# A change to a kernel

A Trainium2 kernel in raw Bass. Each change is traced through the code before it is run; then its result is given, and at the end why.

## The inputs

From the reference program:

~~~python
D_MODEL = 1024
BATCH = 1
SEQ = 256
DEPTH = 1
CHUNK = 64
MIX_WIDTH = D_MODEL
HGRN_WIDTH = MIX_WIDTH // 2
HGRN_HEAD_DIM = 128
HGRN_HEADS = HGRN_WIDTH // HGRN_HEAD_DIM
POOL_WIDTH = MIX_WIDTH - HGRN_WIDTH
POOL_WINDOWS = (2, 4, 8, 16)
N_POOL_GROUPS = len(POOL_WINDOWS)
POOL_GW = POOL_WIDTH // N_POOL_GROUPS
IN_COLS = 4 * HGRN_WIDTH + POOL_WIDTH
N_EXPERTS = 32
TOP_K = 4
D_FF = D_MODEL
SWIGLU_LIMIT = 7.0
SWIGLU_ALPHA = 1.702
EXPERT_BLOCK = 256
NORM_EPS = 1e-6
kernel_name = 'hybrid_hgrn2_pool_moe'
_drawn_inputs = setup_inputs
def setup_inputs(seed: int = 0) -> dict:
    key = jax.random.key(seed)
    ks = jax.random.split(key, 20)
    def nrm(k, shape, scale):
        return jax.random.normal(k, shape, jnp.float32) * scale
    return {
        'x': nrm(ks[0], (BATCH, SEQ, D_MODEL), 1.0),
        'norm1_g': 1.0 + nrm(ks[1], (DEPTH, D_MODEL), 0.02),
        'w_in': nrm(ks[2], (DEPTH, D_MODEL, IN_COLS), D_MODEL ** -0.5),
        'hgrn_lb': nrm(ks[3], (DEPTH + 1, HGRN_WIDTH), 0.5),
        'hgrn_norm_g': 1.0 + nrm(ks[4], (DEPTH, HGRN_HEAD_DIM), 0.02),
        'pool_w': nrm(ks[5], (DEPTH, N_POOL_GROUPS, POOL_GW, POOL_GW), POOL_GW ** -0.5),
        'pool_scale': 1.0 + nrm(ks[6], (DEPTH, POOL_WIDTH), 0.02),
        'w_out': nrm(ks[7], (DEPTH, MIX_WIDTH, D_MODEL), MIX_WIDTH ** -0.5),
        'norm2_g': 1.0 + nrm(ks[8], (DEPTH, D_MODEL), 0.02),
        'router_w': nrm(ks[9], (DEPTH, D_MODEL, N_EXPERTS), D_MODEL ** -0.5),
        'router_b': nrm(ks[10], (DEPTH, N_EXPERTS), 0.01),
        'w_gate': nrm(ks[11], (DEPTH, N_EXPERTS, D_MODEL, D_FF), D_MODEL ** -0.5),
        'b_gate': nrm(ks[12], (DEPTH, N_EXPERTS, D_FF), 0.01),
        'w_up': nrm(ks[13], (DEPTH, N_EXPERTS, D_MODEL, D_FF), D_MODEL ** -0.5),
        'b_up': nrm(ks[14], (DEPTH, N_EXPERTS, D_FF), 0.01),
        'w_down': nrm(ks[15], (DEPTH, N_EXPERTS, D_FF, D_MODEL), D_FF ** -0.5),
        'b_down': nrm(ks[16], (DEPTH, N_EXPERTS, D_MODEL), 0.01),
        'norm_f_g': 1.0 + nrm(ks[17], (D_MODEL,), 0.02),
    }
def setup_inputs(seed=0):
    import zlib
    import numpy as np
    out = dict(_drawn_inputs(seed))
    spreads = {}
    factors = {'b_gate': 8.0, 'b_up': 21.642, 'b_down': 8.0, 'norm_f_g': 8.307}
    for name, (base, spread) in spreads.items():
        noise = np.random.default_rng([zlib.crc32(name.encode()), seed]).standard_normal(out[name].shape)
        drawn = base * np.exp(spread * noise) if base else spread * noise
        out[name] = __import__('jax').numpy.asarray(drawn.astype(out[name].dtype))
    for name, factor in factors.items():
        out[name] = (out[name] * factor).astype(out[name].dtype)
    return out
~~~

## The kernel

This version passes the check below. Parts that the changes do not touch are left out, as marked.

~~~python
from contextlib import ExitStack
import numpy as np
import concourse.bass as bass
from concourse import mybir
ALU = mybir.AluOpType
ACT = mybir.ActivationFunctionType
AX = mybir.AxisListType
F32 = mybir.dt.float32
I32 = mybir.dt.int32
U32 = mybir.dt.uint32
P = 128
D = 1024
SEQ = 256
T = SEQ // P
KC = D // P
HALF = 512
NH = D // HALF
HEADS = 4
CHUNK = 64
LEVELS = (128, 64, 32, 16, 8, 4, 2, 1)
SMALL = 32
WINDOWS = (2, 4, 8, 16)
E = 32
TOPK = 4
SLOTS = 64
PASSES = SEQ // SLOTS
PAIRS = E // 2
BODIES = PAIRS // 2
ROWS = 2
RING = 16
QUARTERS = KC // ROWS
CPP = 3 * QUARTERS * 2
FRONT = 14
AHEAD = 1
LIMIT = 7.0
ALPHA = 1.702
EPS = 1e-6
TAB = PASSES * E + 2
def layer_constants():
    t = np.arange(P)
    parts = {
# ... lines 42 to 44 left out
        "slot": np.tile(np.arange(SLOTS), (P, 1)),
        "expert": np.tile(np.arange(E), (P, 1)),
# ... lines 47 to 52 left out
    parts["short"] = np.tile(np.concatenate([n / np.minimum(np.arange(1, w + 1), n) for n in WINDOWS]), (P, 1))
    at, cols = {}, 0
    for k, a in parts.items():
        at[k] = (cols, a.shape[1])
        cols += a.shape[1]
    return np.concatenate([a.astype(np.float32) for a in parts.values()], 1), at
def hybrid_hgrn2_pool_moe(nc, A, out):
    _, const_at = layer_constants()
# ... lines 61 to 64 left out
    with ExitStack() as ctx:
        sems = {}
        def sem(name):
            if name not in sems:
                sems[name] = ctx.enter_context(nc.semaphore(name))
            return sems[name]
        def sb(name, shape, dt=F32):
            return ctx.enter_context(nc.sbuf_tensor(name, shape, dt))
        bank = [ctx.enter_context(nc.psum_tensor(f"bank{i}", [P, HALF], F32)) for i in range(8)]
        ring = sb("ring", [P, RING, ROWS, D])
        x = sb("x", [P, T, D])
        hn = sb("hn", [P, T, D])
        consts = sb("consts", [P, sum(n for _, n in const_at.values())])
        work = sb("work", [P, 13056])
        which_rows = sb("which", [3 * E, 2, P])
        at = [0]
        def view(n):
            at[0] += n
            return work[:, at[0] - n:at[0]]
        hT = view(KC * SEQ).rearrange("p (c t) -> p c t", c=KC)
        vv = view(T * HALF).rearrange("p (t n) -> p t n", t=T)
        scT = view(HEADS * T * P).rearrange("p (a t) -> p a t", t=P)
        scX = view(HEADS * P).rearrange("p (h t) -> p h t", t=P)
# ... lines 88 to 96 left out
        sigg = lv[1].rearrange("p (t n) -> p t n", t=T)
        ocT = work[:, at[0] - 2048:at[0]].rearrange("p (c t) -> p c t", c=KC)
        uu = hn[:, 0, :].rearrange("p (g t) -> p g t", g=HEADS)
        cs = hn[:, 1, :].rearrange("p (g t) -> p g t", g=HEADS)
        at[0] = 0
        xsT = [view(KC * P).rearrange("p (c s) -> p c s", c=KC) for _ in range(2)]
        bias = view(D)
        at[0] = 2048 + 4096
        gt, sg, up, yy, spare = (view(D) for _ in range(5))
        actT = view(D).rearrange("p (c s) -> p c s", c=KC)
        gtT = view(T * P)
        pick = view(T * P).rearrange("p (t s) -> p t s", t=T)
        pickg = view(T * P).rearrange("p (t s) -> p t s", t=T)
        parts = work[:, 5120:5120 + T * P].rearrange("p (t s) -> p t s", t=T)
        assert at[0] <= 13056
        which = which_rows[:]
        def small(name, n, dt=F32):
            return sb(name, [P, n], dt)
        g1, g2 = small("g1", KC), small("g2", KC)
        lbr = sb("lbr", [P, 2, HEADS])
        lb, oml = small("lb", HEADS), small("oml", HEADS)
        pool_w = sb("pool_w_sb", [P, HEADS, P])
        pool_s, hnorm = small("pool_s", HEADS), small("hnorm", 1)
        router = sb("router", [P, KC, E])
        rbias = small("rbias", E)
        ss, ms, rstd, expo = small("ss", 8), small("ms", 8), small("rstd", 8), small("expo", 8)
        expo2 = small("expo2", 8)
        ssb, rstdb, rstdc = small("ssb", 4), small("rstdb", 2), small("rstdc", 2)
        ssc, msb, msc = small("ssc", 4), small("msb", 2), small("msc", 2)
        two = small("two", HEADS)
        logits = sb("logits", [P, T, E])
        top = sb("top", [P, T, 8])
        topi = sb("topi", [P, T, 8], U32)
        ntop, psum_, rps = small("ntop", T), small("psum_", T), small("rps", T)
        prob = sb("prob", [P, T, TOPK])
        hit = sb("hit", [P, T * TOPK, E])
        hitg = sb("hitg", [P, T * TOPK, E])
        chosen = sb("chosen", [P, T, E])
        posn = sb("posn", [P, T, E])
        table = sb("table", [P, 2 * T, TAB])
        cur = sb("cur", [P, 2 * T, 2])
        most = small("most", 1)
        flag = sb("flag", [P, 1], I32)
        def const(name):
            a, n = const_at[name]
            return consts[:, a:a + n]
        ident, before, ones, thrice = const("ident"), const("before"), const("ones"), const("thrice")
        slot_no, expert_no = const("slot"), const("expert")
        masks = const("masks").rearrange("p (l t) -> p l t", t=SMALL)
        short = const("short").rearrange("p (g t) -> p g t", g=len(WINDOWS))
        landed = [sem(f"landed{s}") for s in range(RING)]
        ring_read = sem("ring_read")
        def slot_of(i, j):
            return (FRONT + CPP * i + j) % RING
        def landed_at(n, i, j):
            turns = (FRONT + CPP * i + j) // RING + (slot_of(i, j) >= FRONT)
            return 16 * turns + n * (16 * 2 * CPP // RING)
        BACK = FRONT - RING + 1
        aside = ((19, (gt, sg)), (21, (up, yy)), (26, (actT.rearrange("p c s -> p (c s)"),
                                                       xsT[1].rearrange("p c s -> p (c s)"))),
                 (33, (work[:, 3072:4096], work[:, 4096:5120])), (40, (work[:, 5120:6144], spare)))
        def chunk(pair, j):
            w = A[("w_gate", "w_up", "w_down")[j // (2 * QUARTERS)]]
            c = ROWS * (j % (2 * QUARTERS) // 2)
            return w[0, pair * 2 + j % 2].rearrange("(c p) n -> p c n", p=P)[:, c:c + ROWS, :]
        def load_aside(eng, k):
            j, rows = aside[k]
            for c in range(ROWS):
                eng.dma_start(rows[c], chunk(j // CPP, j % CPP)[:, c, :]).then_inc(sem(f"aside_in{k}"), 16)
        def from_aside(eng, k):
            j, rows = aside[k]
            eng.wait_ge(sem(f"aside_in{k}"), 16 * ROWS)
            eng.wait_ge(ring_read, AHEAD + j + BACK)
            for c in range(ROWS):
                ins = eng.tensor_copy(ring[:, slot_of(0, j), c], rows[c])
            ins.then_inc(landed[slot_of(0, j)], 16)
        def aside_used(eng, k):
            j = aside[k][0]
            eng.wait_ge(landed[slot_of(0, j)], landed_at(0, 0, j))
        def w_out_half(s):
            return ring[:, 2 * s:2 * s + 2].rearrange("p s c n -> p (s c) n")
        def front_block(s):
            return ring[:, 2 * s:2 * s + 2].rearrange("p s c n -> p (s c n)").rearrange("p (c n) -> p c n", c=KC)
        def overflowed(eng):
            eng.wait_ge(sem("flag_ready"), 1)
            return eng.value_load(flag[0:1, 0:1], min_val=0, max_val=1)
        def product_done(eng, name, b, s):
            if b == 0:
                eng.wait_ge(sem(name), 1)
            else:
                eng.wait_ge(ring_read, AHEAD + 2 * s + 2)
        def lvl(b, half):
            return b.rearrange("p (n two h) -> p n two h", two=2, h=half)
        block = ctx.enter_context(nc.Block())
        @block.sync
        def _(sp):
            for t in range(T):
                sp.dma_start(x[:, t, :], x_dram[:, t, :]).then_inc(sem(f"x_in{t}"), 16)
            for s, col in enumerate((1, 0, 2, 4, 3)):
                if s:
                    sp.dma_start(front_block(s), w_in[:, :, col * HALF:(col + 1) * HALF]).then_inc(sem(f"front_in{s}"), 16)
                    continue
                for h in range(2):
                    r = slice(h * HALF // 2, (h + 1) * HALF // 2)
                    sp.dma_start(front_block(s)[:, :, r],
                                 w_in[:, :, col * HALF:(col + 1) * HALF][:, :, r]).then_inc(sem(f"front_in0_{h}"), 16)
            for s, h in ((5, 1), (6, 0)):
                sp.dma_start(w_out_half(s), w_out[:, 4 * h:4 * h + 4, :]).then_inc(sem(f"front_in{s}"), 16)
            first = [j for j, _ in aside]
            for j in range(2 * CPP):
                if j not in first:
                    if j + BACK > 0:
                        sp.wait_ge(ring_read, AHEAD + j + BACK)
                    sp.dma_start(ring[:, slot_of(0, j)], chunk(j // CPP, j % CPP)).then_inc(landed[slot_of(0, j)], 16)
            def load(n, i, pair):
                p = n * 2 + i
                for j in range(CPP):
                    w = A[("w_gate", "w_up", "w_down")[j // (2 * QUARTERS)]]
                    c = ROWS * (j % (2 * QUARTERS) // 2)
                    e = sp.snap(pair * 2 + j % 2)
                    src = w[0, e].rearrange("(c p) n -> p c n", p=P)[:, c:c + ROWS, :]
                    sp.wait_ge(ring_read, AHEAD + p * CPP + j + BACK)
                    sp.dma_start(ring[:, slot_of(i, j)], src).then_inc(landed[slot_of(i, j)], 16)
            with sp.Fori(1, BODIES) as n:
                for i in range(2):
                    load(n, i, n * 2 + i)
            over = overflowed(sp)
            with sp.If(over > 0):
                with sp.Fori(1, PASSES) as c:
                    with sp.Fori(0, BODIES) as n:
                        for i in range(2):
                            load(c * BODIES + n, i, n * 2 + i)
            for t in range(T):
                for nh in range(NH):
                    r = slice(nh * HALF, (nh + 1) * HALF)
                    sp.wait_ge(sem("out_ready"), T * t + nh + 1)
                    sp.dma_start(out_dram[:, t, r], x[:, t, r]).then_inc(sem("out_sent"), 16)
            sp.wait_ge(sem("out_sent"), 16 * T * NH)
        @block.gpsimd
        def _(pool):
            pool.memset(expo[:], -0.5).then_inc(sem("expo_set"), 1)
            pool.memset(scT, 0.0).then_inc(sem("scT_zero"), 1)
            pool.memset(lv[3], 1.0).then_inc(sem("resets"), 1)
            pool.wait_ge(sem("resets"), 1)
            pool.memset(lv[3].rearrange("p (n c) -> p n c", c=CHUNK)[:, :, 0:1], 0.0).then_inc(sem("resets"), 1)
            pool.memset(table[:], -1.0).then_inc(sem("table_set"), 1)
            pool.wait_ge(sem("expo_set"), 1)
            def rsqrt(o, i, n, name):
                for t in range(T):
                    pool.wait_ge(sem(f"{name}_mean"), t + 1)
                    pool.tensor_tensor(o[:, n * t:n * (t + 1)], i[:, n * t:n * (t + 1)], expo[:, 0:n],
                                       ALU.pow).then_inc(sem(f"{name}_rstd"), 1)
            rsqrt(rstd, ms, 1, "norm1")
            rsqrt(rstd, ms, HEADS, "head")
            rsqrt(rstdb, msb, 1, "norm2")
            for k in range(1, len(aside)):
                from_aside(pool, k)
            rsqrt(rstdc, msc, 1, "normf")
        @block.scalar
        def _(act):
            def dma(dst, src, name):
                act.dma_start(dst, src, allow_slow_non_contiguous=True).then_inc(sem(name), 16)
            act.wait_ge(sem("expo_set"), 1)
            act.activation(expo2[:], expo[:], ACT.Square).then_inc(sem("squared"), 1)
            dma(consts[:, 0:P], A["consts"][:, 0:P], "ident_in")
            dma(g1[:], A["norm1_g"][0].rearrange("(c p) -> p c", p=P), "g1_in")
            for r in range(2):
                dma(lbr[:, r, :], A["hgrn_lb"][r].rearrange("(c p) -> p c", p=P), "lb_in")
# ... lines 265 to 276 left out
            for b in range(2):
                product_done(act, "f_done", b, 0)
                act.activation(fs[:, b * HALF:(b + 1) * HALF], bank[4 + b][:], ACT.Sigmoid).then_inc(sem("f_sig"), 1)
            act.wait_ge(sem("k_ready"), 1)
            act.activation(fs, fs, ACT.Ln).then_inc(sem("logf_ready"), 1)
            for b in range(2):
                product_done(act, "q_done", b, 1)
                act.activation(lv[0][:, b * HALF:(b + 1) * HALF], bank[6 + b][:], ACT.Sigmoid).then_inc(sem("q_sig"), 1)
            def level_exp(n):
                act.wait_ge(sem("diff_ready"), n + 1)
                act.activation(lv[n % 4], lv[n % 4], ACT.Exp).then_inc(sem("decay_ready"), 1)
# ... lines 288 to 317 left out
            for h in range(HEADS):
                act.wait_ge(sem("oT_done"), h // 2 + 1)
                act.activation(ocT[:, h, :], bank[4 + h // 2][:, h % 2 * SEQ:(h % 2 + 1) * SEQ], ACT.Copy,
                               scale=hnorm[:, 0:1]).then_inc(sem("heads_ready"), 1)
            for m, name in enumerate(("b_gate", "b_up", "b_down")):
                dma(bias[m * E:(m + 1) * E, :], A[name][0], "bias_in")
            dma(bias[3 * E:3 * E + 1, :], A["norm_f_g"].rearrange("(o d) -> o d", o=1), "normf_in")
            for k in (0, 1, 3):
                load_aside(act, k)
            for q in range(T * NH):
                act.wait_ge(sem("mixed"), q + 1)
                r = slice(q % NH * HALF, (q % NH + 1) * HALF)
                act.activation(hn[:, q // NH, r], x[:, q // NH, r], ACT.Square,
                               accum_out=ssb[:, q:q + 1]).then_inc(sem("norm2_sum"), 1)
                if q % NH:
                    t = q // NH
                    act.wait_ge(sem("norm2_rstd"), t + 1)
                    act.activation(hn[:, t, :], x[:, t, :], ACT.Copy, scale=rstdb[:, t:t + 1]).then_inc(sem("rows_ready"), 1)
# ... lines 336 to 344 left out
            def pair_steps(n, i, pair):
                p = n * 2 + i
                act.wait_ge(sem("gt_ready"), p * 2 + 2)
                act.wait_ge(sem("gated"), AHEAD + p)
                act.activation(sg, gt, ACT.Sigmoid, scale=ALPHA).then_inc(sem("sg_ready"), 1)
                aside_used(act, 2)
                act.wait_ge(sem("combined"), AHEAD + p * 4)
                act.wait_ge(sem("gtT_done"), p + 1)
                act.copy(gtT, bank[0][:, 0:T * P]).then_inc(sem("gtT_ready"), 1)
                for h in range(2):
                    act.wait_ge(sem("actT_done"), p * 2 + h + 1)
                    act.copy(actT[:, 4 * h:4 * h + 4, :], bank[h][:].rearrange("p (c s) -> p c s", c=4)).then_inc(sem("actT_ready"), 1)
                act.wait_ge(sem("half_done"), p * 3 + 3)
                act.copy(yy[:, 0:HALF], bank[4][:]).then_inc(sem("y0_ready"), 1)
            over = overflowed(act)
            with act.Fori(0, BODIES) as n:
                for i in range(2):
                    pair_steps(n, i, n * 2 + i)
            with act.If(over > 0):
                with act.Fori(1, PASSES) as c:
                    with act.Fori(0, BODIES) as n:
                        for i in range(2):
                            pair_steps(c * BODIES + n, i, n * 2 + i)
                act.wait_ge(sem("added"), AHEAD + PASSES * PAIRS * 4)
            for q in range(T * NH):
                act.wait_ge(sem("added"), AHEAD + PAIRS * 4 - T * NH + q + 1)
                t, r = q % T, slice(q // T * HALF, (q // T + 1) * HALF)
                act.activation((gt, sg)[t][:, r], x[:, t, r], ACT.Square,
                               accum_out=ssc[:, NH * t + q // T:NH * t + q // T + 1]).then_inc(sem("normf_sum"), 1)
        @block.tensor
        def _(pe):
            def mm(o, l, r, first, last):
                return pe.matmul(o, l, r, start=first, stop=last)
            def turn(rows, t, h, b0, name):
                for c in range(4):
                    ins = pe.transpose(bank[b0 + 2 * t + h][:, c * P:(c + 1) * P],
                                       rows[:, t, (4 * h + c) * P:(4 * h + c + 1) * P], ident)
                    if c == 2 and b0 == 0 and t == 0 and h == 0:
                        ins.then_inc(ring_read, AHEAD)
                ins.then_inc(sem(name), 1)
            def keep_clock(n, b, operand):
                for _ in range(n):
                    mm(bank[b][:, 0:P], operand, operand, True, True)
# ... lines 388 to 390 left out
            for h in range(2):
                for t in range(T):
                    pe.wait_ge(sem("hn_ready"), t + 1)
                    turn(hn, t, h, 0, "hT_done")
            def columns_first(s, b0, name, between=None):
                w = front_block(s)
                if s:
                    pe.wait_ge(sem(f"front_in{s}"), 16)
                for m in range(HEADS):
# ... lines 400 to 403 left out
                    for c in range(KC):
                        if s == 0 and m == 0 and c % 4 == 0:
                            pe.wait_ge(sem("hT_ready"), 2 + 2 * (c // 4))
                        if c == KC - 1 and m == HEADS - 1:
                            ins.then_inc(ring_read, 1)
                        ins = mm(bank[b0 + m // 2][:, m % 2 * SEQ:(m % 2 + 1) * SEQ], w[:, c, m * P:(m + 1) * P],
                                 hT[:, c, :], c == 0, c == KC - 1)
                    if m % 2:
                        ins.then_inc(ring_read if m == HEADS - 1 else sem(name), 1)
            def tokens_first(s, name):
                w = front_block(s)
                pe.wait_ge(sem(f"front_in{s}"), 16)
                for t in range(T):
                    for c in range(KC):
                        if c == KC - 1 and t == T - 1:
                            ins.then_inc(ring_read, 1)
                        ins = mm(bank[t][:], hT[:, c, t * P:(t + 1) * P], w[:, c, :], c == 0, c == KC - 1)
                    ins.then_inc(ring_read if t == T - 1 else sem(name), 1)
            def score(n):
                half = LEVELS[n] if n < len(LEVELS) else 0
                if half:
                    pe.wait_ge(sem("level_ready"), n + 1)
                    m = lv[n % 4].rearrange("p (h t) -> p h t", h=HEADS)
                    keys, queries = m, m
                else:
                    keys, queries = (b.rearrange("p (h t) -> p h t", h=HEADS) for b in (ks, qs))
                for h in range(HEADS):
                    if half == 128:
                        ins = mm(bank[4][:, h * P:(h + 1) * P], keys[:, h, 0:P], queries[:, h, P:2 * P], True, True)
                        continue
                    for t in range(T):
                        a = h * T + t
                        if half == 64:
                            ins = mm(bank[5][0:64, a * 64:(a + 1) * 64], keys[:, h, t * P:t * P + 64],
                                     queries[:, h, t * P + 64:t * P + 128], True, True)
                        elif half == 32:
                            for b in range(2):
                                o = t * P + 64 * b
                                ins = mm(bank[6][64 * b:64 * b + 32, a * 32:(a + 1) * 32], keys[:, h, o:o + 32],
                                         queries[:, h, o + 32:o + 64], True, True)
                        else:
                            bk, c0 = {3: (7, 0), 4: (7, 256), 5: (4, 0), 6: (4, 256), 7: (5, 0), 8: (5, 256)}[n]
                            for b in range(4):
                                o = t * P + 32 * b
                                ins = mm(bank[bk][32 * b:32 * b + 32, c0 + a * 32:c0 + (a + 1) * 32],
                                         keys[:, h, o:o + 32], queries[:, h, o:o + 32], True, True)
                ins.then_inc(sem("scored"), 1)
# ... lines 451 to 464 left out
            for g in range(HEADS):
                pe.wait_ge(sem("pool_in"), g + 1)
                pe.wait_ge(sem("u_ready"), 2)
                ins = mm(bank[2 + g // 2][:, g % 2 * SEQ:(g % 2 + 1) * SEQ], pool_w[:, g, :], uu[:, g, :], True, True)
                if g % 2:
                    ins.then_inc(sem("pool_done"), 1)
            pe.wait_ge(sem("diag_ready"), 4)
            for t in range(T):
                for h in range(HEADS):
                    o = bank[6 + t][:, h * P:(h + 1) * P]
                    v_h = [vv[:, u, h * P:(h + 1) * P] for u in range(T)]
                    ins = mm(o, scT[:, h * T + t, :], v_h[t], True, t == 0)
                    if t:
                        ins = mm(o, scX[:, h, :], v_h[0], False, True)
                ins.then_inc(sem("o_done"), 1)
            def w_out_rows(t, nh, s, between=None):
                rows, c0 = w_out_half(s), 4 if s == 5 else 0
                for c in range(4):
                    if t == T - 1 and nh == NH - 1 and c == 3:
                        ins.then_inc(ring_read, 1)
                    if c == 1 and between:
                        between()
                    ins = mm(bank[2 * t + nh][:], ocT[:, c0 + c, t * P:(t + 1) * P],
                             rows[:, c, nh * HALF:(nh + 1) * HALF], s == 5 and c == 0, s == 6 and c == 3)
                return ins
            pe.wait_ge(sem("front_in5"), 16)
            pe.wait_ge(sem("gg_ready"), 2)
            for nh in range(NH):
                pe.wait_ge(sem("pooled_ready"), 4)
                w_out_rows(0, nh, 5)
            for t in range(T):
                pe.wait_ge(sem("o_ready"), t + 1)
                for h in range(HEADS):
                    ins = pe.transpose(bank[4 + h // 2][:, h % 2 * SEQ + t * P:h % 2 * SEQ + (t + 1) * P],
                                       ob[:, t, h * P:(h + 1) * P], ident)
                    if t and h % 2:
                        ins.then_inc(sem("oT_done"), 1)
            for nh in range(NH):
                ins = w_out_rows(1, nh, 5)
            ins.then_inc(ring_read, 1)
            pe.wait_ge(sem("front_in6"), 16)
            pe.wait_ge(sem("heads_ready"), HEADS)
            for nh in range(NH):
                w_out_rows(0, nh, 6).then_inc(sem("proj_done"), 1)
            w_out_rows(1, 0, 6).then_inc(sem("proj_done"), 1)
            def bias_rows(i, m, b0, halves=range(NH)):
                for nh in halves:
                    mm(bank[b0 + nh][:], which[m * E:(m + 1) * E, i, :],
                       bias[m * E:(m + 1) * E, nh * HALF:(nh + 1) * HALF], True, False)
            def route(t):
                for c in range(KC):
                    if c % 4 == 0:
                        pe.wait_ge(sem("hT2_ready"), 2 * t + c // 4 + 1)
                    g = c % 4
                    ins = mm(bank[2 + t][g * E:(g + 1) * E, 0:P], router[:, c, :], hT[:, c, t * P:(t + 1) * P],
                             c < 4, c >= 4)
                ins.then_inc(sem("parts_done"), 1)
            def turn_logits(t):
                pe.wait_ge(sem("parts_ready"), t + 1)
                mm(bank[2 + t][:, P:P + E], parts[:, t, :], thrice, True, True).then_inc(sem("logits_done"), 1)
            def bias_rows(i, m, b0, halves=range(NH)):
                for nh in halves:
                    mm(bank[b0 + nh][:], which[m * E:(m + 1) * E, i, :],
                       bias[m * E:(m + 1) * E, nh * HALF:(nh + 1) * HALF], True, False)
            for q in range(3):
                pe.wait_ge(sem("mixed"), q + 1)
                turn(x, q // 2, q % 2, 4, "hT2_done")
            route(0)
            w_out_rows(1, 1, 6, lambda: turn_logits(0)).then_inc(ring_read, 1)
            pe.wait_ge(sem("which_ready"), 1)
            pe.wait_ge(sem("bias_in"), 48)
            bias_rows(0, 0, 0, (0,))
            pe.wait_ge(sem("mixed"), 4)
            turn(x, 1, 1, 4, "hT2_done")
            bias_rows(0, 0, 0, (1,))
            route(1)
            keep_clock(1, 6, ones)
            turn_logits(1)
            pe.wait_ge(sem("chosen_ready"), 1)
            mm(bank[4][:, 0:E], before, chosen[:, 0, :], True, True)
            mm(bank[4][:, E:2 * E], ones, chosen[:, 0, :], True, False)
            keep_clock(6, 6, ones)
            pe.wait_ge(sem("chosen_ready"), 2)
            mm(bank[4][:, E:2 * E], before, chosen[:, 1, :], False, True).then_inc(sem("pos_done"), 1)
            mm(bank[5][:, 0:E], ones, chosen[:, 0, :], True, False)
            mm(bank[5][:, 0:E], ones, chosen[:, 1, :], False, True).then_inc(sem("count_done"), 1)
            keep_clock(2, 6, ones)
            def gather():
                for c in range(KC):
                    for t in range(T):
                        ins = mm(bank[6 + c // 4][:, c % 4 * P:(c % 4 + 1) * P], hn[:, t, c * P:(c + 1) * P],
                                 pick[:, t, :], t == 0, t == T - 1)
                    if c % 4 == 3:
                        ins.then_inc(sem("gathered"), 1)
            pe.wait_ge(sem("pick_ready"), 1)
            pe.wait_ge(sem("rows_ready"), 2)
            gather()
            def product(n, i, m, b0, lhs, operand, mid=None):
                if m:
                    bias_rows(i, m, b0)
                for k in range(QUARTERS):
                    j = 2 * QUARTERS * m + 2 * k
                    for e in range(2):
                        pe.wait_ge(landed[slot_of(i, j + e)], landed_at(n, i, j + e))
                    if k % 2 == 0:
                        operand(k // 2)
                    if k == 2 and mid:
                        mid()
                    for nh in range(NH):
                        for c in range(ROWS * k, ROWS * (k + 1)):
                            for e in range(2):
                                r = slice(e * SLOTS, (e + 1) * SLOTS)
                                ins = mm(bank[b0 + nh][r, :], lhs[:, c, r],
                                         ring[:, slot_of(i, j + e), c % ROWS, nh * HALF:(nh + 1) * HALF],
                                         False, c == KC - 1)
                                if c % ROWS == ROWS - 1 and nh == NH - 1:
                                    ins.then_inc(ring_read, 1)
                        if k == QUARTERS - 1 and nh == 0:
                            ins.then_inc(sem("half_done"), 1)
            def pair_steps(n, i, pair):
                p = n * 2 + i
                product(n, i, 0, 0, xsT[i], lambda h: pe.wait_ge(sem("xs_ready"), p * 2 + h + 1))
                def gates_turned():
                    pe.wait_ge(sem("gt_ready"), p * 2 + 2)
                    pe.wait_ge(sem("pickg_ready"), p + 1)
                    for t in range(T):
                        ins = pe.transpose(bank[0][:, t * P:(t + 1) * P], pickg[:, t, :], ident)
                    ins.then_inc(sem("gtT_done"), 1)
                pe.wait_ge(sem("up_read"), AHEAD + p * 2)
                product(n, i, 1, 2, xsT[i], lambda h: None, gates_turned)
                pe.wait_ge(sem("pick_ready"), p + 2)
                pe.wait_ge(sem("added"), AHEAD + p * 4)
                gather()
                pe.wait_ge(sem("gtT_ready"), p + 1)
                for h in range(2):
                    pe.wait_ge(sem("act_ready"), p * 2 + h + 1)
                    for c in range(4):
                        ins = pe.transpose(bank[h][:, c * P:(c + 1) * P],
                                           up[:, (4 * h + c) * P:(4 * h + c + 1) * P], ident)
                    ins.then_inc(sem("actT_done"), 1)
                product(n, i, 2, 4, actT, lambda h: pe.wait_ge(sem("actT_ready"), p * 2 + h + 1),
                        lambda: bias_rows(1 - i, 0, 0))
                pe.wait_ge(sem("xs_ready"), p * 2 + 4)
                for nh in range(NH):
                    pe.wait_ge(sem(f"y{nh}_ready"), p + 1)
                    for t in range(T):
                        mm(bank[6 - 2 * nh + t][:], gtT[:, t * P:(t + 1) * P], yy[:, nh * HALF:(nh + 1) * HALF],
                           True, True).then_inc(sem("combined"), 1)
            with pe.Fori(0, BODIES) as n:
                for i in range(2):
                    pair_steps(n, i, n * 2 + i)
            over = overflowed(pe)
            with pe.If(over > 0):
                with pe.Fori(1, PASSES) as c:
                    with pe.Fori(0, BODIES) as n:
                        for i in range(2):
                            pair_steps(c * BODIES + n, i, n * 2 + i)
            pe.wait_ge(sem("normf_in"), 16)
            for nh in range(NH):
                mm(bank[2 + nh][:], ones[3 * E:3 * E + 1, :], bias[3 * E:3 * E + 1, nh * HALF:(nh + 1) * HALF],
                   True, True).then_inc(sem("normf_wide"), 1)
        @block.vector
        def _(dve):
            steps = [0]
            def seq(ins):
                steps[0] += 1
                ins.then_inc(sem("dve_step"), 1)
                dve.wait_ge(sem("dve_step"), steps[0])
            def ahead(ins, name):
                ins.then_inc(sem(name), AHEAD)
                dve.wait_ge(sem(name), AHEAD)
            def mean(o, i, scale, name):
                dve.tensor_scalar(o, i, scale, EPS, ALU.mult, ALU.add).then_inc(sem(name), 1)
# ... lines 638 to 640 left out
            for t in range(T):
                dve.wait_ge(sem("norm1_rstd"), t + 1)
                dve.tensor_scalar(hn[:, t, :], x[:, t, :], rstd[:, t:t + 1], None, ALU.mult).then_inc(sem("hn_ready"), 1)
            def from_turned(t, h, b0, g, done, count, name):
                dve.wait_ge(sem(done), count)
                dve.tensor_tensor(hT[:, 4 * h:4 * h + 4, t * P:(t + 1) * P],
                                  bank[b0 + 2 * t + h][:].rearrange("p (c t) -> p c t", c=4),
                                  g[:, 4 * h:4 * h + 4].unsqueeze(2).broadcast_to([P, 4, P]),
                                  ALU.mult).then_inc(sem(name), 1)
# ... lines 650 to 666 left out
            for b in range(2):
                dve.wait_ge(sem("q_sig"), b + 1)
                r = slice(b * HALF, (b + 1) * HALF)
                seq(dve.tensor_tensor(qs[:, r], bank[6 + b][:], lv[0][:, r], ALU.mult))
            kv, qv = ks, qs
# ... lines 672 to 674 left out
            def wide(a):
                return a.broadcast_to([P, HEADS, CHUNK])
            for n, half in enumerate(LEVELS):
                m = lv[n % 4]
                m4 = m.rearrange("p (h c t) -> p h c t", h=HEADS, c=4)
# ... lines 680 to 686 left out
                elif half == 64:
                    for c in (0, 2):
                        dve.tensor_tensor(m4[:, :, c, :], wide(b4[:, :, c, CHUNK - 1:]), b4[:, :, c, :], ALU.subtract)
                        last = dve.tensor_copy(m4[:, :, c + 1, :], b4[:, :, c + 1, :])
                else:
                    bl, ml = lvl(bs, half), lvl(m, half)
                    blocks = HEADS * SEQ // (2 * half)
# ... lines 694 to 697 left out
                def finish(n):
                    half = LEVELS[n]
                    dve.wait_ge(sem("decay_ready"), n + 1)
                    ml, kl, ql = lvl(lv[n % 4], half), lvl(ks, half), lvl(qs, half)
                    dve.tensor_tensor(ml[:, :, 0, :], ml[:, :, 0, :], kl[:, :, 0, :], ALU.mult)
                    dve.tensor_tensor(ml[:, :, 1, :], ml[:, :, 1, :], ql[:, :, 1, :], ALU.mult).then_inc(sem("level_ready"), 1)
# ... lines 704 to 711 left out
            seq(ins)
            for g, w in enumerate(WINDOWS):
                ins = dve.scalar_tensor_tensor(uu[:, g, w:], cs[:, g, 0:SEQ - w], 1.0 / w, uu[:, g, w:], ALU.mult, ALU.add)
            seq(ins)
            seq(dve.tensor_tensor(cs[:, :, 0:short.shape[2]], cs[:, :, 0:short.shape[2]], short, ALU.mult))
            for g, w in enumerate(WINDOWS):
                dve.scalar_tensor_tensor(uu[:, g, :], cs[:, g, :], 1.0 / w, uu[:, g, :], ALU.mult,
                                         ALU.subtract).then_inc(sem("pool_in"), 1)
            dve.wait_ge(sem("scored"), 9)
            for l, (bk, c0) in enumerate(((7, 0), (7, 256), (4, 0), (4, 256), (5, 0), (5, 256))):
                ins = dve.tensor_tensor(picked[:, l, :].rearrange("p (a t) -> p a t", a=8),
                                        bank[bk][:, c0:c0 + 256].rearrange("p (a t) -> p a t", a=8),
# ... lines 724 to 727 left out
            for b in range(4):
                r = slice(32 * b, 32 * b + 32)
                dve.tensor_copy(scT[r, :, r], fine[r, :].rearrange("p (a t) -> p a t", a=8)).then_inc(sem("diag_ready"), 1)
            for t in range(T):
# ... lines 732 to 744 left out
            def add_mixed(t, nh):
                r = slice(nh * HALF, (nh + 1) * HALF)
                if t and nh:
                    dve.wait_ge(ring_read, AHEAD + FRONT)
                else:
                    dve.wait_ge(sem("proj_done"), 2 * t + nh + 1)
                dve.tensor_tensor(x[:, t, r], bank[2 * t + nh][:], x[:, t, r], ALU.add).then_inc(sem("mixed"), 1)
            def mean_of_halves(o, i, t, name, sums):
                dve.wait_ge(sem(f"{name}_sum"), sums)
                seq(dve.tensor_tensor(i[:, 2 * t:2 * t + 1], i[:, 2 * t:2 * t + 1], i[:, 2 * t + 1:2 * t + 2], ALU.add))
                mean(o[:, t:t + 1], i[:, 2 * t:2 * t + 1], 1.0 / D, f"{name}_mean")
            def logit_parts(t):
                dve.wait_ge(sem("parts_done"), t + 1)
                dve.tensor_copy(parts[:, t, :], bank[2 + t][:, 0:P]).then_inc(sem("parts_ready"), 1)
# ... lines 759 to 771 left out
            def place_tokens():
                dve.wait_ge(sem("pos_done"), 1)
                dve.wait_ge(sem("chosen_ready"), 2)
                seq(dve.scalar_tensor_tensor(posn[:], bank[4][:, 0:2 * E].rearrange("p (t e) -> p t e", t=T), 1.0,
                                             chosen[:], ALU.add, ALU.mult))
                seq(dve.tensor_scalar(table[:, 0:T, 0:E], posn[:], -1.0, None, ALU.add))
                pick_slots(0, table[:, 0, 0:2])
                pick_slots(1, table[:, 1, 0:2]).then_inc(sem("pick_ready"), 1)
            def pick_slots(t, pos):
                return dve.tensor_tensor(pick[:, t, :].rearrange("p (e s) -> p e s", e=2),
                                         slot_no.unsqueeze(1).broadcast_to([P, 2, SLOTS]),
                                         pos.unsqueeze(2).broadcast_to([P, 2, SLOTS]), ALU.is_equal)
            def pick_rows(i, first):
                return dve.tensor_copy(which[:, i, :].rearrange("q (e s) -> q e s", e=2),
                                       thrice[0:3 * E, bass.ds(first, 2)].unsqueeze(2).broadcast_to([3 * E, 2, SLOTS]))
            def pick_gates(pos, gates):
                for t in range(T):
                    for e in range(2):
                        b = dve.tensor_scalar(pickg[:, t, e * SLOTS:(e + 1) * SLOTS], slot_no, pos[:, t, e:e + 1],
                                              gates[:, t, e:e + 1], ALU.is_equal, ALU.mult)
                b.then_inc(sem("pickg_ready"), 1)
# ... lines 793 to 819 left out
            def choose(p, i, pair):
                dve.tensor_copy(cur[:], table[:, :, bass.ds(p * 2 + 2, 2)]).then_inc(sem("cur_ready"), 1)
                dve.wait_ge(sem("cur_ready"), p + 1)
                pick_rows(1 - i, dve.snap((pair + 1) % PAIRS * 2))
                for t in range(T):
                    a = pick_slots(t, cur[:, t, :])
                a.then_inc(sem("pick_ready"), 1)
                pick_gates(cur[:, 0:T, :], cur[:, T:2 * T, :])
            def gathered_rows(buf, count):
                for h in range(2):
                    dve.wait_ge(sem("gathered"), count + h + 1)
                    dve.tensor_tensor(buf[:, 4 * h:4 * h + 4, :], bank[6 + h][:].rearrange("p (c s) -> p c s", c=4),
                                      g2[:, 4 * h:4 * h + 4].unsqueeze(2).broadcast_to([P, 4, P]),
                                      ALU.mult).then_inc(sem("xs_ready"), 1)
# ... lines 834 to 841 left out
            ahead(dve.tensor_reduce(most[:], bank[5][:, 0:E], AX.X, ALU.max), "up_read")
            dve.tensor_scalar(flag[:], most[:], float(SLOTS), None, ALU.is_gt).then_inc(sem("flag_ready"), 1)
            from_aside(dve, 0)
            def pair_steps(n, i, pair):
                p = n * 2 + i
                first = AHEAD + p * CPP + FRONT
                aside_used(dve, 0)
                for h in range(2):
                    if h:
                        dve.wait_ge(ring_read, first + CPP // 3)
                    else:
                        dve.wait_ge(sem("half_done"), p * 3 + 1)
                    dve.tensor_scalar(gt[:, h * HALF:(h + 1) * HALF], bank[h][:], LIMIT, None, ALU.min)\
                       .then_inc(sem("gt_ready"), 1)
                dve.wait_ge(sem("sg_ready"), p + 1)
                dve.tensor_tensor(gt, gt, sg, ALU.mult).then_inc(sem("gated"), 1)
                dve.wait_ge(sem("gtT_done"), p + 1)
                dve.wait_ge(sem("gathered"), p * 2 + 2)
                choose(p, i, pair)
                aside_used(dve, 1)
                for h in range(2):
                    if h:
                        dve.wait_ge(ring_read, first + 2 * CPP // 3)
                    else:
                        dve.wait_ge(sem("half_done"), p * 3 + 2)
                    dve.tensor_scalar(up[:, h * HALF:(h + 1) * HALF], bank[2 + h][:], LIMIT, -LIMIT, ALU.min,
                                      ALU.max).then_inc(sem("up_read"), 1)
                dve.wait_ge(sem("gated"), AHEAD + p + 1)
                for h in range(2):
                    dve.wait_ge(sem("up_read"), AHEAD + p * 2 + h + 1)
                    r = slice(h * HALF, (h + 1) * HALF)
                    dve.scalar_tensor_tensor(up[:, r], up[:, r], 1.0, gt[:, r], ALU.add, ALU.mult).then_inc(sem("act_ready"), 1)
                aside_used(dve, 2)
                gathered_rows(xsT[1 - i], p * 2 + 2)
                dve.wait_ge(ring_read, first + CPP)
                dve.wait_ge(sem("combined"), AHEAD + p * 4)
                dve.tensor_copy(yy[:, HALF:D], bank[5][:]).then_inc(sem("y1_ready"), 1)
                dve.wait_ge(sem("added"), AHEAD + p * 4)
                for nh in range(NH):
                    for t in range(T):
                        r = slice(nh * HALF, (nh + 1) * HALF)
                        dve.wait_ge(sem("combined"), AHEAD + p * 4 + T * nh + t + 1)
                        dve.tensor_tensor(x[:, t, r], bank[6 - 2 * nh + t][:], x[:, t, r], ALU.add).then_inc(sem("added"), 1)
            over = overflowed(dve)
# ... lines 886 to 888 left out
            with dve.If(over > 0):
                with dve.Fori(1, PASSES) as c:
                    with dve.Fori(0, BODIES) as n:
                        for i in range(2):
                            pair_steps(c * BODIES + n, i, n * 2 + i)
                dve.wait_ge(sem("added"), AHEAD + PASSES * PAIRS * 4)
            dve.wait_ge(sem("added"), AHEAD + PAIRS * 4)
            for t in range(T):
                mean_of_halves(msc, ssc, t, "normf", T * (NH - 1) + t + 1)
# ... lines 898 to 904 left out
_INS = ["x", "norm1_g", "w_in", "hgrn_lb", "hgrn_norm_g", "pool_w", "pool_scale", "w_out", "norm2_g", "router_w",
        "router_b", "w_gate", "b_gate", "w_up", "b_up", "w_down", "b_down", "norm_f_g"]
def kernel(**inputs):
# ... lines 908 to 914 left out
    for name, a in arrays.items():
        args[name[3:]] = nc.dram_tensor(name, a.shape, mybir.dt.from_np(a.dtype), kind="ExternalInput").ap()
    out = nc.dram_tensor("out", (1, SEQ, D), F32, kind="ExternalOutput").ap()
# ... lines 918 to 921 left out
~~~

## The check

Each version is built for the chip and then run in the instruction-level simulator with its race detector on. The run must end, and the outputs must be finite and agree with the reference within bounds. A version can fail by a data race, a semaphore race, a deadlock, NaN or inf, wrong values, a read of memory that it has not written, or a refusal by the build. The simulator fills memory that was never written with NaN and refuses most reads of bytes that still belong to an earlier tile.

## Change 1, to the kernel above

~~~diff
--- before.py
+++ after.py
@@ -148,9 +148,11 @@
         ring_read = sem("ring_read")
         def slot_of(i, j):
             return (FRONT + CPP * i + j) % RING
+        def loads(q):
+            return ROWS if q >= 2 * CPP - 2 else 1
         def landed_at(n, i, j):
-            turns = (FRONT + CPP * i + j) // RING + (slot_of(i, j) >= FRONT)
-            return 16 * turns + n * (16 * 2 * CPP // RING)
+            q, mine = CPP * i + j, [q for q in range(2 * CPP) if slot_of(0, q) == slot_of(i, j)]
+            return 16 * (1 + sum(loads(o) for o in mine if o < q)) + n * 16 * sum(loads(o) for o in mine)
         BACK = FRONT - RING + 1
         aside = ((19, (gt, sg)), (21, (up, yy)), (26, (actT.rearrange("p c s -> p (c s)"),
                                                        xsT[1].rearrange("p c s -> p (c s)"))),
@@ -202,12 +204,23 @@
                                  w_in[:, :, col * HALF:(col + 1) * HALF][:, :, r]).then_inc(sem(f"front_in0_{h}"), 16)
             for s, h in ((5, 1), (6, 0)):
                 sp.dma_start(w_out_half(s), w_out[:, 4 * h:4 * h + 4, :]).then_inc(sem(f"front_in{s}"), 16)
+            def fill(i, j, src):
+                slot, q = slot_of(i, j), CPP * i + j
+                if loads(q) == 1:
+                    sp.dma_start(ring[:, slot], src).then_inc(landed[slot], 16)
+                    return
+                sp.dma_start(ring[:, slot, 0], src[:, 0, :]).then_inc(landed[slot], 16)
+                last_rows.append((slot, src))
+                if q == 2 * CPP - 1:
+                    for s, rows in last_rows[-2:]:
+                        sp.dma_start(ring[:, s, 1], rows[:, 1, :]).then_inc(landed[s], 16)
+            last_rows = []
             first = [j for j, _ in aside]
-            for j in range(2 * CPP):
-                if j not in first:
-                    if j + BACK > 0:
-                        sp.wait_ge(ring_read, AHEAD + j + BACK)
-                    sp.dma_start(ring[:, slot_of(0, j)], chunk(j // CPP, j % CPP)).then_inc(landed[slot_of(0, j)], 16)
+            for q in range(2 * CPP):
+                if q not in first:
+                    if q + BACK > 0:
+                        sp.wait_ge(ring_read, AHEAD + q + BACK)
+                    fill(q // CPP, q % CPP, chunk(q // CPP, q % CPP))
             def load(n, i, pair):
                 p = n * 2 + i
                 for j in range(CPP):
@@ -216,7 +229,7 @@
                     e = sp.snap(pair * 2 + j % 2)
                     src = w[0, e].rearrange("(c p) n -> p c n", p=P)[:, c:c + ROWS, :]
                     sp.wait_ge(ring_read, AHEAD + p * CPP + j + BACK)
-                    sp.dma_start(ring[:, slot_of(i, j)], src).then_inc(landed[slot_of(i, j)], 16)
+                    fill(i, j, src)
             with sp.Fori(1, BODIES) as n:
                 for i in range(2):
                     load(n, i, n * 2 + i)
@@ -570,16 +583,22 @@
                         operand(k // 2)
                     if k == 2 and mid:
                         mid()
-                    for nh in range(NH):
-                        for c in range(ROWS * k, ROWS * (k + 1)):
+                    rows = range(ROWS * k, ROWS * (k + 1))
+                    order = [(nh, c) for nh in range(NH) for c in rows]
+                    if loads(CPP * i + j) > 1:
+                        order = [(nh, c) for c in rows for nh in range(NH)]
+                    for nh, c in order:
+                        if c % ROWS and nh == 0 and loads(CPP * i + j) > 1:
                             for e in range(2):
-                                r = slice(e * SLOTS, (e + 1) * SLOTS)
-                                ins = mm(bank[b0 + nh][r, :], lhs[:, c, r],
-                                         ring[:, slot_of(i, j + e), c % ROWS, nh * HALF:(nh + 1) * HALF],
-                                         False, c == KC - 1)
-                                if c % ROWS == ROWS - 1 and nh == NH - 1:
-                                    ins.then_inc(ring_read, 1)
-                        if k == QUARTERS - 1 and nh == 0:
+                                pe.wait_ge(landed[slot_of(i, j + e)], landed_at(n, i, j + e) + 16)
+                        for e in range(2):
+                            r = slice(e * SLOTS, (e + 1) * SLOTS)
+                            ins = mm(bank[b0 + nh][r, :], lhs[:, c, r],
+                                     ring[:, slot_of(i, j + e), c % ROWS, nh * HALF:(nh + 1) * HALF],
+                                     False, c == KC - 1)
+                            if c % ROWS == ROWS - 1 and nh == NH - 1:
+                                ins.then_inc(ring_read, 1)
+                        if c == KC - 1 and nh == 0:
                             ins.then_inc(sem("half_done"), 1)
             def pair_steps(n, i, pair):
                 p = n * 2 + i
~~~

### Trace

**Step 1. The hunks.**
- Hunk 1: adds `loads(q)` and rewrites `landed_at`, which gives the targets of the waits on `landed[0..15]`.
- Hunk 2: adds `fill` and `last_rows`. The static load loop calls `fill` with a flat index `q`. It touches ring slots, `landed` and SP's issue order.
- Hunk 3: the dynamic `load` calls `fill(i, j, src)`.
- Hunk 4: in `product`, the order of (nh, c) changes where `loads > 1`, a wait at `landed_at + 16` is added, and the `half_done` test changes. It touches banks `b0 + nh`, `ring_read`, `half_done` and `landed`.

**Step 2. Which loads are split.** QUARTERS = 8/2 = 4 and CPP = 3·4·2 = 24, so 2·CPP = 48. `loads(q)` is 2 for q = 46 and 47 only, which is i = 1, j = 22, 23: the last quarter of `w_down` in the second pair. Their slots are (14+46)%16 = 12 and 13. Slot 12 serves q = 14, 30, 46, and slot 13 serves q = 15, 31, 47. Every other slot still serves three single loads.

**Step 3. Does `landed_at` agree with the old targets elsewhere?**
- q = 0: slot 14. The old form gives 0 + 1 turns = 16; the new gives 16·(1+0) = 16.
- q = 33: slot 15. Old (47//16 = 2) + 1 = 3 turns; new has q = 1 and 17 before it, so 48.
- q = 40: slot 6. Old 54//16 = 3 turns; new has 8 and 24 before it, so 48. The `aside_used` calls pass j up to 40 with i = 0, and `CPP * i + j` is then 40, so they agree.

Per body, an ordinary slot gains 48, as before. Slots 12 and 13 gain 16·(1+1+2) = 64. At n = 0, q = 14 waits for 16, q = 30 for 32, q = 46 for 48 and then 64. At n = 1, q = 14 waits for 16 + 64 = 80. At n = 31, the last body with overflow, the second target for q = 46 is 48 + 1984 + 16 = 2048, and 32·64 = 2048 have been posted. The totals match. No aside chunk (19, 21, 26, 33, 40) uses slot 12 or 13.

**Step 4. Does `fill` write the right bytes once the slot is free?** In the static loop, q = 46 waits for `AHEAD + 46 + BACK` = 1 + 46 − 1 = 46. The previous occupant of slot 12, q = 30, is done at 1 + 14 + 31 = 46. For q = 47 the threshold is 47, and q = 31 is done there. Row 1 of both slots is issued only at q = 47, after both waits. SP's order is slot 12 row 0, slot 13 row 0, slot 12 row 1, slot 13 row 1. `src[:, 1, :]` is a [128, 1024] view, matching `ring[:, s, 1]`.

In the dynamic loops `last_rows[-2:]` holds the two entries just appended in that traced body, and each snapped `e` belongs to the same body. The destinations and sources are right, so no old chunk is overwritten early.

**Step 5. Can the late row 1 starve PE?** PE at q = 46 needs row 0 of slots 12 and 13. SP reaches q = 47 when q = 31 has been read, which needs nothing from q = 46. Row 1 then follows with no wait between. The next loads, q = 62 and 63 in flat count, need `ring_read` from q = 46 and 47, which PE gives after the row-1 waits. No cycle forms.

**Step 6. PE's reordered products.** For k = 3, m = 2, i = 1, `rows` is (6, 7) and `order` is (0,6), (1,6), (0,7), (1,7). The added wait runs at (0,7), where `c % ROWS` = 1 and nh = 0, for both e. Products with c = 6 read `ring[..., 0, ...]` and those with c = 7 read `ring[..., 1, ...]`, so each row has a wait named for it.

`half_done` is attached at c = 7, nh = 0, to the e = 1 product, the last write to bank 4. In the unsplit order this is the same instruction as before. `ring_read` goes to the two products at c = 7, nh = 1, which end all reads of the two slots. Bank 5 still receives c = 6 before c = 7, and interleaving banks 4 and 5 leaves accumulation alone, as each bank keeps its own bits. No instruction carries both increments. The counts that DVE and ACT wait for are unchanged.

**Step 7. What can satisfy the row-0 wait?** For q = 46 at n = 0 PE executes `pe.wait_ge(landed[slot_of(i, j + e)], landed_at(n, i, j + e))` with target 48 on `landed[12]`, whose value is 32 after q = 30. The increments then outstanding are
`sp.dma_start(ring[:, slot, 0], src[:, 0, :]).then_inc(landed[slot], 16)` and
`sp.dma_start(ring[:, s, 1], rows[:, 1, :]).then_inc(landed[s], 16)`.
Is the second held until the first completes? Between the two SP issues stand only slot 13's `ring_read` wait for 47 and its row-0 issue. Neither waits on `landed[12]`. PE's read of row 0 does not gate row 1 either.

So both transfers can be in flight on one semaphore. Sharing SP's queue does not put all of row 0's increments before row 1's: the Trainium skill (DMA: Bandwidth & Descriptors) states that completion is not FIFO per issuing engine, and that each of the 16 SDMA engines posts its own +1. It warns that with two DMAs in flight on one semaphore the earlier target can be filled by the later DMA's early completions. For instance, ten engines' worth from row 0 and six from row 1 make 32 + 16 = 48 while part of row 0 is stale. The wait at 48 can thus be met by different increments. The wait at 64 needs all of both and is sound.

**Step 8. Did the old ring close this by other means?** Before the change each slot had one load outstanding: the next load waited for `ring_read` of the chunk, itself behind the `landed` wait. Where several DMAs share a semaphore, the printed waits take the full total: `bias_in` at 48, `aside_in{k}` at 16·ROWS, `out_sent` at 16·T·NH. The split first block uses separate names, `front_in0_{h}`. The row-0 wait at 48 is the only printed intermediate target with a second increment pending. Slot 13 has the same shape, row 0 and row 1 having nothing but slot 12's row 1 between them. The pattern recurs in every body.

**Step 9. Left-out lines.** The hidden parts of `choose_experts`, `columns_first`, `kernel` and `layer_constants` do not decide this; the writers and waiters of `landed` for these slots are printed.

**Step 10. Weighing.** Counts, slot reuse, bank order and progress all close. What stays open is the row-0 wait on `landed[12]` and `landed[13]`, met at the second pair's last down-projection quarter in the first body, whether or not tokens overflow. The matmuls' row-0 reads could also race with the DMA's writes, but that follows from the same ambiguous wait, which comes first. With timely completions the values would come out right, so wrong values are less likely than a report from the race detector. The forecast is a semaphore race. The remaining doubt is whether the check treats two DMAs of one queue as ordered.

Verdict before the run: it fails with a semaphore race (chance of passing: 10 in 100).

### Result

The version failed with a semaphore race.

~~~text
SemaphoreRace: PE (I-2023) waits for semaphore $112 landed12 >= 48, which can be met by SP (I-143) (incremented it to 48) and also by SP (I-146) (incremented it to 64): on hardware the wait may pass after either.
~~~

## Trying a fix

Step 7 found it: PE's wait for 48 on `landed12` can be met by SP's row-0 load (I-143) or row-1 load (I-146). Slot 13 matches. Row 1 needs its own semaphore per slot; `landed_at` then counts one increment per chunk, keeping the split.

~~~diff
--- before.py
+++ after.py
@@ -153,5 +153,5 @@
         def landed_at(n, i, j):
             q, mine = CPP * i + j, [q for q in range(2 * CPP) if slot_of(0, q) == slot_of(i, j)]
-            return 16 * (1 + sum(loads(o) for o in mine if o < q)) + n * 16 * sum(loads(o) for o in mine)
+            return 16 * (1 + sum(o < q for o in mine)) + n * 16 * len(mine)
         BACK = FRONT - RING + 1
         aside = ((19, (gt, sg)), (21, (up, yy)), (26, (actT.rearrange("p c s -> p (c s)"),
@@ -214,5 +214,5 @@
                 if q == 2 * CPP - 1:
                     for s, rows in last_rows[-2:]:
-                        sp.dma_start(ring[:, s, 1], rows[:, 1, :]).then_inc(landed[s], 16)
+                        sp.dma_start(ring[:, s, 1], rows[:, 1, :]).then_inc(sem(f"late_in{s}"), 16)
             last_rows = []
             first = [j for j, _ in aside]
@@ -591,5 +591,5 @@
                         if c % ROWS and nh == 0 and loads(CPP * i + j) > 1:
                             for e in range(2):
-                                pe.wait_ge(landed[slot_of(i, j + e)], landed_at(n, i, j + e) + 16)
+                                pe.wait_ge(sem(f"late_in{slot_of(i, j + e)}"), 16 + n * 16)
                         for e in range(2):
                             r = slice(e * SLOTS, (e + 1) * SLOTS)
~~~

Only row 0 can now meet 48 on `landed12` or `landed13`; row 1 has `late_in12` and `late_in13`, at 16 per body. The next increments follow `ring_read` from products behind both waits. Each slot gains 48 per body on `landed`, as before the change. The risks are two more semaphores, one more counted expression on PE, and a fault in the reordered products that the first report hid. The counts close, so a pass is likely. Chance of passing: 90 in 100.

The patched version passed the check.

The run confirms that separate semaphores for row 1, with one `landed` increment per chunk, pass the check; the patched version was not run on a chip. The patch cures the fault: PE's row-0 wait now counts only row 0's load. It gives up nothing of the split, since both rows may still be in flight together, and adds two semaphores. The three edits were tested only together. The printed lines show no other place to mend.

## Why change 1 failed

The deciding rule is in the Trainium skill (DMA: Bandwidth & Descriptors): each engine posts its own +1 and completion is not FIFO per issuing engine, so a target short of the total can be met partly by the later DMA. Before the change, each slot's next load waited for `ring_read` of the chunk before it. The page reports stale reads on trn2 from this pattern, so a chip could multiply stale row-0 bytes (not run).

The trace in hindsight. Step 7 decided it, and the result bears it out; steps 2, 4 and 7 hold. Step 3 says that the `aside_used` calls pass j up to 40, but the printed calls take only `aside[0]` to `aside[2]`, so j = 19, 21 and 26; its target for q = 40 is right all the same. The result settles step 10's doubt: in judging this wait, the detector does not take row 0's increment to come before row 1's, although SP issues both. The race of the row-0 reads with the DMA's writes, named in step 10, has the same origin, and the patched version removes it, because `landed` at 48 there needs row 0 alone. No deciding step rested on left-out lines.

To carry over. When several DMAs, such as the parts of one split load, increment the same semaphore, check every wait below the full total. Unless the later DMA's increment is ordered after that wait, or after the increments that the wait counts, such a wait does not show which DMA arrived.
